# A change to a kernel

A Trainium2 kernel in Tile. Each change is traced through the code before it is run; then its result is given, and at the end why.

## The inputs

From the reference program:

~~~python
D_MODEL = 2048
BATCH = 1
SEQ = 512
DEPTH = 1
CTX_LEN = 256
GRID_W = 64
CHUNK = 128
EPS = 1e-6
ADA_CHUNKS = 6
R_HEADS = 8
R_DK = 64
R_DV = 128
R_QK = R_HEADS * R_DK
R_WIDTH = R_HEADS * R_DV
ROPE_BASE = 10000.0
M_HEADS = 4
M_DK = 128
M_DV = 256
M_QK = M_HEADS * M_DK
M_WIDTH = M_HEADS * M_DV
M_CONV = 3
M_N_GATES = 2 * 2 * M_HEADS
P_HEADS = 8
P_NKEYS = 128
P_EXPERTS = P_NKEYS * P_NKEYS
P_DQ = 256
P_TOPK = 16
P_BLOCK = 128
IN_SPLITS = (R_QK, R_QK, R_WIDTH, R_WIDTH, M_QK, M_QK, M_WIDTH, M_WIDTH, M_N_GATES, D_MODEL, D_MODEL)
IN_COLS = 2 * R_QK + 2 * R_WIDTH + 2 * M_QK + 2 * M_WIDTH + M_N_GATES + 2 * D_MODEL
kernel_name = 'hybrid_retention_mlstm_peer_dit'
_drawn_inputs = setup_inputs
def setup_inputs(seed: int = 0) -> dict:
    key = jax.random.key(seed)
    ks = jax.random.split(key, 24)
    f32 = jnp.float32
    def nrm(k, shape, scale):
        return jax.random.normal(k, shape, f32) * scale
    x = nrm(ks[0], (BATCH, SEQ, D_MODEL), 1.0)
    c = nrm(ks[1], (BATCH, D_MODEL), 1.0)
    ctx = nrm(ks[2], (BATCH, CTX_LEN, D_MODEL), 1.0)
    c_ctx = nrm(ks[3], (D_MODEL,), 1.0)
    w_ada = nrm(ks[4], (DEPTH, D_MODEL, ADA_CHUNKS * D_MODEL), D_MODEL ** -0.5)
    b_ada = nrm(ks[5], (DEPTH, ADA_CHUNKS * D_MODEL), 0.02)
    norm1_g = 1.0 + nrm(ks[6], (DEPTH, D_MODEL), 0.02)
    w_in = nrm(ks[7], (DEPTH, D_MODEL, IN_COLS), D_MODEL ** -0.5)
    decay_logit = jnp.log(2.0 ** (5.0 + jnp.arange(R_HEADS, dtype=f32)) - 1.0)
    ret_decay = decay_logit[None, None, :] + nrm(ks[8], (DEPTH, 2, R_HEADS), 0.05)
    m_conv = nrm(ks[9], (DEPTH, M_CONV, 2 * M_QK), M_CONV ** -0.5)
    gate_base = jnp.stack([jnp.zeros((M_HEADS,), f32), jnp.linspace(3.0, 6.0, M_HEADS, dtype=f32)])
    m_gate_bias = gate_base[None, None] + nrm(ks[10], (DEPTH, 2, 2, M_HEADS), 0.1)
    w_ret_out = nrm(ks[11], (DEPTH, R_WIDTH, D_MODEL), R_WIDTH ** -0.5)
    w_mlstm_out = nrm(ks[12], (DEPTH, M_WIDTH, D_MODEL), M_WIDTH ** -0.5)
    w_out = nrm(ks[13], (DEPTH, D_MODEL, D_MODEL), D_MODEL ** -0.5)
    norm2_g = 1.0 + nrm(ks[14], (DEPTH, D_MODEL), 0.02)
    peer_query = nrm(ks[15], (DEPTH, D_MODEL, P_HEADS * P_DQ), D_MODEL ** -0.5)
    peer_keys = nrm(ks[16], (DEPTH, P_HEADS, 2, P_NKEYS, P_DQ // 2), (P_DQ // 2) ** -0.5)
    peer_down = nrm(ks[17], (DEPTH, P_EXPERTS, D_MODEL), D_MODEL ** -0.5)
    peer_up = nrm(ks[18], (DEPTH, P_EXPERTS, D_MODEL), P_HEADS ** -0.5)
    final_g = 1.0 + nrm(ks[19], (D_MODEL,), 0.02)
    return {'x': x, 'c': c, 'ctx': ctx, 'c_ctx': c_ctx, 'w_ada': w_ada, 'b_ada': b_ada,
            'norm1_g': norm1_g, 'w_in': w_in, 'ret_decay': ret_decay, 'm_conv': m_conv,
            'm_gate_bias': m_gate_bias, 'w_ret_out': w_ret_out, 'w_mlstm_out': w_mlstm_out,
            'w_out': w_out, 'norm2_g': norm2_g, 'peer_query': peer_query, 'peer_keys': peer_keys,
            'peer_down': peer_down, 'peer_up': peer_up, 'final_g': final_g}
def setup_inputs(seed=0):
    import zlib
    import numpy as np
    out = dict(_drawn_inputs(seed))
    spreads = {}
    factors = {'norm1_g': 3.253, 'norm2_g': 2.921, 'final_g': 2.904}
    for name, (base, spread) in spreads.items():
        noise = np.random.default_rng([zlib.crc32(name.encode()), seed]).standard_normal(out[name].shape)
        drawn = base * np.exp(spread * noise) if base else spread * noise
        out[name] = jnp.asarray(drawn.astype(out[name].dtype))
    for name, factor in factors.items():
        out[name] = (out[name] * factor).astype(out[name].dtype)
    return out
~~~

## The kernel

This version passes the check below. Parts that the changes do not touch are left out, as marked.

~~~python
from contextlib import contextmanager
import numpy as np
import concourse.bass as bass
import concourse.bacc as bacc
import concourse.tile as tile
from concourse import mybir
F32 = mybir.dt.float32
F32R = mybir.dt.float32r
I32 = mybir.dt.int32
U32 = mybir.dt.uint32
AF = mybir.ActivationFunctionType
OP = mybir.AluOpType
# ... lines 13 to 16 left out
P = 128
D = 2048
KT = D // P
T = 512
TB = T // P
TC = 256
EPS = 1e-6
RH, RDK, RDV = 8, 64, 128
MH, MDK, MDV = 4, 128, 256
# ... lines 26 to 78 left out
def pack(i):
# ... lines 80 to 87 left out
    a["wada_s"] = f(wa[:, :D].reshape(8, 2, P, 4, 512).transpose(3, 0, 2, 1, 4).reshape(4, 8, P, 1024))
    a["wada_r"] = f(wa[:, D:].T.reshape(5 * KT, P, 2, D // 2).transpose(0, 2, 1, 3))
# ... lines 90 to 93 left out
    gp = np.zeros((D, P), wi.dtype)
# ... lines 95 to 107 left out
    a["conv"] = f(i["m_conv"][0].reshape(3, 8, P).transpose(2, 1, 0).reshape(P, 24))
    for n, k in (("wro", "w_ret_out"), ("wmo", "w_mlstm_out")):
        a[n] = f(i[k][0].reshape(8, P, KT, P).transpose(2, 1, 0, 3).reshape(KT, P, 1024))
    for n, k in (("wo", "w_out"), ("wq", "peer_query")):
        a[n] = f(i[k][0].reshape(2, 8, P, KT, P).transpose(3, 0, 2, 1, 4).reshape(KT, 2, P, 1024))
    a["keys"] = f(i["peer_keys"][0].reshape(16, NKEY, P).transpose(2, 0, 1))
    dn = i["peer_down"][0]
    a["dn"] = f(dn.reshape(P, P, 2, 8, P).transpose(0, 2, 4, 3, 1).reshape(P, 2, P, 1024))
    a["dnr"] = f(dn)
    up = i["peer_up"][0]
    a["up"] = f(up)
    a["upt"] = f(up.reshape(P // GRP, GRP, P, 8, 256).transpose(0, 3, 2, 1, 4).reshape(P // GRP, 8, P, 1024))
# ... lines 120 to 130 stand in the diff
X1_BUFS = 8
# ... lines 132 to 143 stand in the diff
for _j in range(4):
    for _c in range(_j, 4):
        VAR[_j, _c] = len(VAR)
V_MX, V_M, V_A, V_Z = 10, 14, 18, 22
NVAR = 24
class K:
    def __init__(self, nc, tc, a, out, dbg=None, upto="end"):
        self.nc, self.tc, self.a, self.out, self.dbg, self.upto = nc, tc, a, out, dbg, upto
        self.V, self.S, self.G, self.TE, self.SY = nc.vector, nc.scalar, nc.gpsimd, nc.tensor, nc.sync
    todo, LATE = (), 7
    mixing, STEPS = None, (3, 11)
    def dump(self, name, ap):
        if self.dbg is not None:
            self.dbg(name, ap)
    @contextmanager
    def weights(self, raw, ws):
        with self.tc.tile_pool(name="wpool", bufs=1, reuse_waits="tile") as p:
            self.wp, self.nraw, self.nws = p, raw, ws
            yield
    @contextmanager
    def psum(self, mix=0):
        with self.tc.tile_pool(name="psum", bufs=1, space=PSUM, reuse_waits="tile") as p:
            self.psp, self.mix = p, mix
            yield
    def ps(self, name="acc"):
        return self.psp.tile([P, T], F32, tag="ps", name=name, bufs=8 - self.mix)
    def pm(self, name):
        return self.psp.tile([P, T], F32, tag="mx", name=name, bufs=self.mix) if self.mix else self.ps(name)
    def pg(self, name, dt=F32, shape=None):
        return self.pgp.tile(shape or [P, T], dt, tag="pg", name=name)
    def raw(self, src):
        r = self.wp.tile([P, 1024], F32, tag="raw", name="raw", bufs=self.nraw)
        self.SY.dma_start(r, src)
        return r
    def weight(self, src):
        with self.tc.high_priority(offset=AHEAD):
            r = self.raw(src)
            w = self.wp.tile([P, 2, 1024], F32R, tag="ws", name="ws", bufs=self.nws)
            self.S.copy(w[:, 0], r)
            self.V.tensor_sub(w[:, 1], r, w[:, 0].bitcast(F32))
        return w
    def split(self, hi, lo, src):
        self.S.copy(hi, src)
        self.V.tensor_sub(lo, src, hi.bitcast(F32))
    def mm3(self, out, l, r, start, stop):
        mm = self.TE.matmul
# ... lines 190 to 192 left out
    def flush(self):
        todo, self.todo = self.todo, []
        for f in todo:
            f()
    def tjob(self, srcs, targets, nk=KT, order=range(8)):
        n = 0
        for u, src in enumerate(srcs):
            w = self.weight(src)
            for k8 in order if u else range(8):
                if n == self.LATE:
                    self.flush()
                if n in self.STEPS and self.mixing:
                    next(self.mixing, None)
                c = slice(k8 * P, (k8 + 1) * P)
                for ps, rhs in targets:
                    self.last = self.mm3(ps, (w[:, 0, c], w[:, 1, c]), rhs(u * 8 + k8), n == 0, n == nk - 1)
                n += 1
    def tt(self, name, j, targets):
        i = TT_BASE[name] + j
        self.tjob([self.a["wt"][i, 0], self.a["wt"][i, 1]], targets)
# ... lines 213 to 225 stand in the diff
        ps = self.ps("ss")
        for b in range(n):
            self.TE.matmul(ps[:, b:b + 1], lhsT=sums[:, b * P:(b + 1) * P], rhs=self.ones[:, 0:1], start=True, stop=True)
        v, r, t = (pool.tile([P, n], F32, name=f"{x}{n}", bufs=1) for x in ("rmsv", "rmsr", "rmst"))
        V.tensor_scalar(v, ps[:, :n], 1.0 / D, EPS, OP.mult, OP.add)
        self.rstd(v, r, t)
        def spread():
            ps = self.ps("rows")
            self.rows(ps, lambda b: r[:, b:b + 1], n)
            self.S.copy(out, ps[:, :n * P])
        if late is None:
            spread()
        else:
            late.append(spread)
    def run(self):
        tc, a = self.tc, self.a
        with tc.tile_pool(name="cst", bufs=1) as cp, tc.tile_pool(name="dram", bufs=1, space=DRAM) as dp:
            self.cp, self.dp = cp, dp
            cst = cp.tile([P, NCP], F32, name="cst")
            self.SY.dma_start(cst, a["const"][:, :NCP])
            self.ident = cst[:, C_ID:C_ID + P]
            self.iota = cst[:, C_IO:C_IO + P]
            self.ones = cst[:, C_ONE:C_ONE + P]
            self.iota16 = cst[:, C_IA:C_IA + 16]
            self.gn = cp.tile([P, 3, KT], F32, name="gn")
            self.SY.dma_start(self.gn, a["gn"])
            self.bada = cp.tile([P, 6 * KT], F32, name="bada")
            self.SY.dma_start(self.bada, a["bada"])
            self.ada = cp.tile([P, 4 * KT], F32, name="ada")
            self.r2 = cp.tile([P, T], F32, name="r2")
            with self.weights(RAW_BUFS, WS_BUFS):
                with tc.tile_pool(name="pgb", bufs=PG_BUFS, reuse_waits="tile") as pgp:
# ... lines 258 to 263 left out
    def phase_b(self):
        tc, a, V, S, TE, SY, G = self.tc, self.a, self.V, self.S, self.TE, self.SY, self.G
# ... lines 266 to 268 left out
        tl = lambda n, sh, dt=F32: bp.tile(sh, dt, name=n, bufs=1)
# ... lines 270 to 272 left out
        SY.dma_start(cc, a["cc"])
# ... lines 274 to 283 left out
        tl_r = lambda n, sh, dt=F32: bp.tile(sh, dt, name=n, bufs=3)
        def vout(acc, nh, dv, name):
            res = []
            for b in range(6):
                mean = tl_r("mean", [P, 4])
                V.tensor_reduce(mean[:, :nh], acc[b].rearrange("p (h d) -> p h d", h=nh), AX.X, OP.add)
                V.tensor_scalar(mean[:, :nh], mean[:, :nh], -1.0 / dv, None, OP.mult)
# ... lines 291 to 303 left out
        SY.dma_start(cb, a["const"][:, NCP:C_TF])
        def table(c):
            t = self.pg("tab")
            SY.dma_start(t, a["const"][:, c:c + T])
            return t
        def spill(t, name):
            o = self.dp.tile([P, T], F32, name=name)
            SY.dma_start(o, t)
            return o
        def fetch(o):
            t = self.pg("fetch")
            SY.dma_start(t, o)
            return t
        cctx = tc.tile_pool(name="crp", bufs=1, reuse_waits="tile")
        crp = cctx.__enter__()
        cr = crp.tile([P, 2, D], F32, name="cr")
        for q in range(4):
            for w in range(2):
                ps = self.ps("rows")
                self.rows(ps, lambda b: cc[:, 4 * q + b, w:w + 1])
                S.copy(cr[:, w, q * 512:(q + 1) * 512], ps)
        mod = tl("mod", [P, KT, 4])
# ... lines 326 to 336 stand in the diff
            if u == 7:
                row = self.pg("row")
                S.copy(row[0:2], ps[0:2])
                ps = self.ps("adat")
                for q in range(4):
                    TE.transpose(ps[:, 2 * q:2 * q + 2], row[0:2, q * P:(q + 1) * P], self.ident[0:2, 0:2])
                V.tensor_tensor(mod[:, 4 * n:4 * n + 4, 0:2], ps[:, :8].rearrange("p (q w) -> p q w", w=2),
                                self.bada[:, 4 * n:4 * n + 4].unsqueeze(2).to_broadcast([P, 4, 2]), OP.add)
        gb1 = tl("gb1", [P, KT])
# ... lines 346 to 352 stand in the diff
                                           accum_out=mp[:, k, w, hf:hf + 1])
            V.scalar_tensor_tensor(mod[:, k, 2:4], mp[:, k, :, 0], gb1[:, k:k + 1], mp[:, k, :, 1], op0=OP.add, op1=OP.add)
            V.tensor_scalar(mod[:, k, 2:4], mod[:, k, 2:4], self.gn[:, 0, k:k + 1], None, OP.mult)
        X = [self.pg("x") for _ in range(KT)]
# ... lines 357 to 392 stand in the diff
        hcx = lambda k: HC[k]
        mg = {}
        def gates(kts):
            if not mg:
                mg[0], mg[1] = self.ps("gx"), self.ps("gc")
            for kt in kts:
                u, k8 = divmod(kt, 8)
                if k8 == 0:
                    mg["w"] = self.weight(a["wt"][TT_BASE["mg"], u])
                w, c = mg["w"], slice(k8 * P, (k8 + 1) * P)
                for ps, rhs in ((mg[0], H), (mg[1][:, :TC], HC)):
                    self.mm3(ps, (w[:, 0, c], w[:, 1, c]), rhs[kt], kt == 0, kt == KT - 1)
        for k in range(KT):
            if k < 12:
                for u in (2 * (k % 4), 2 * (k % 4) + 1):
                    shift(k // 4 + 1, u)
            if k + lead < KT:
                scale(k + lead)
# ... lines 411 to 413 left out
            for x, r, w, h, l in ((X[k], rx, 0, hi, lo), (C[k], rc[:, :TC], 1, hc[:, 0], hc[:, 1])):
                V.scalar_tensor_tensor(x, x, s1[:, w:w + 1], r, op0=OP.mult, op1=OP.mult)
                S.activation(h, x, AF.Identity, bias=sh[:, w:w + 1])
                V.scalar_tensor_tensor(l, x, sh[:, w:w + 1], h.bitcast(F32), op0=OP.add, op1=OP.subtract)
# ... lines 418 to 421 left out
            elif k == 15:
# ... lines 423 to 430 left out
        SY.dma_start(gbi, a["gb"][0:64])
        SY.dma_start(gbf, a["gb"][64:128])
        px, pc = mg[0], mg[1]
        L = TC + T
        gctx = tc.tile_pool(name="gsc", bufs=1, reuse_waits="tile")
        gp = gctx.__enter__()
        gt = lambda n, sh: gp.tile(sh, F32, name=n, tag=n)
        GI, GF = gt("GI", [64, L]), gt("GF", [64, L])
# ... lines 439 to 443 left out
        V.tensor_scalar(GI, GI, gbi, None, OP.add)
        V.tensor_scalar(GF, GF, gbf, None, OP.add)
        t1, t2, t3 = gt("g1", [64, L]), gt("g2", [64, L]), gt("g3", [64, L])
        V.scalar_tensor_tensor(t1, GF, -1.0, GF, op0=OP.mult, op1=OP.max)
        S.activation(t1, t1, AF.Exp, scale=-1.0)
        V.tensor_scalar(t2, t1, 1.0, None, OP.add)
        V.tensor_scalar(t3, t2, -1.0, None, OP.add)
# ... lines 451 to 455 left out
        V.scalar_tensor_tensor(GF, GF, 0.0, t2, op0=OP.min, op1=OP.subtract)
        zero = gt("zero", [64, P])
# ... lines 458 to 460 left out
        for c in range(6):
            V.tensor_tensor_scan(ch(t1, c), self.ones[0:64], ch(GF, c), 0.0, OP.mult, OP.add)
        V.tensor_sub(GI, GI, t1)
        for c in range(6):
            V.tensor_tensor_scan(ch(t2, c), ch(GI, c), zero, m[:, c - 1:c] if c else 0.0, OP.max, OP.add)
# ... lines 466 to 468 left out
        sc = tl("sc", [64, 16])
        be = lambda c: ch(b_, c)[:, P - 1:P]
        for c in range(3):
            V.tensor_copy(sc[:, c:c + 1], be(2 + c))
        V.tensor_add(sc[:, 3:5], sc[:, 0:2], sc[:, 1:3])
        V.tensor_add(sc[:, 5:6], sc[:, 3:4], sc[:, 2:3])
        mctx = m[:, 1:2]
        V.tensor_copy(sc[:, 6:7], mctx)
        for c, k in ((1, 0), (2, 3), (3, 5)):
            V.tensor_add(sc[:, 6 + c:7 + c], mctx, sc[:, k:k + 1])
        V.tensor_sub(sc[:, 11:12], be(1), mctx)
        V.tensor_add(sc[:, 10:11], sc[:, 11:12], be(0))
# ... lines 481 to 483 left out
        for j in range(4):
            for c in range(j, 4):
                var.append((u_, 2 + j, None if c == j else sc[:, pre[c - j] + j:pre[c - j] + j + 1], OP.add, len(var), len(var)))
        for base, src, s0, op in ((V_MX, mx_, None, None), (V_M, mt_, None, None), (V_A, mx_, 6, OP.subtract)):
            for c in range(4):
                var.append((src, 2 + c, None if s0 is None else sc[:, s0 + c:s0 + c + 1], op, base + c, base + 3 - c))
        for c in range(2):
            var.append((u_, c, sc[:, 10 + c:11 + c], OP.add, V_Z + c, V_Z + 1 - c))
        def columns(g0):
            Rt = [self.pg("rt") for _ in range(2)]
            rv = lambda lo, hi, v: Rt[v // 4][lo:hi, (v % 4) * P:(v % 4 + 1) * P]
            for src, c, s_, op, vf, vb in var:
                for lo, hi, v in ((0, 32, vf), (32, 64, vb)):
# ... lines 497 to 502 left out
                    if s_ is None:
# ... lines 504 to 507 left out
            for v in range(8):
                TE.transpose(ps[:, v * 64:(v + 1) * 64], rv(0, 64, v), self.ident[0:64, 0:64])
            V.tensor_copy(cols[:, g0:g0 + 8], ps.rearrange("p (v d h) -> p v d h", v=8, d=2)[:, :, :, 0:4])
        cw = tl("cw", [P, 8, 3])
        SY.dma_start(cw, a["conv"].rearrange("p (j k) -> p j k", k=3))
        def conv(ps, n, o, j, scale):
            S.activation(o, ps, AF.Copy, scale=cw[:, j, 1:2])
            V.scalar_tensor_tensor(o[:, 1:n], ps[:, 0:n - 1], cw[:, j, 0:1], o[:, 1:n], op0=OP.mult, op1=OP.add)
            V.scalar_tensor_tensor(o[:, 0:n - 1], ps[:, 1:n], cw[:, j, 2:3], o[:, 0:n - 1], op0=OP.mult, op1=OP.add)
            S.activation(o, o, AF.Silu)
            if scale:
                V.tensor_scalar(o, o, scale, None, OP.mult)
        MK, MQ = [], []
        kn = [self.pg("kn") for _ in range(2)]
        def natural(j, kc, kn):
            ps = self.ps("ktp")
            for c in range(2):
                TE.transpose(ps[:, c * P:(c + 1) * P], kc[:, c * P:(c + 1) * P], self.ident)
            for c in range(2):
                S.copy(kn[c][:, j * P:(j + 1) * P], ps[:, c * P:(c + 1) * P])
        for j in range(4):
# ... lines 529 to 535 left out
            self.todo.append(lambda j=j, kc=kc: natural(j, kc, kn))
            if j:
                self.todo.append(lambda j=j: columns(8 * (j - 1)))
        nst = tl("nst", [P, 2, MH])
        kw = {}
        def key_state():
            S.activation(cols[:, V_M:V_M + 8], cols[:, V_M:V_M + 8], AF.Exp, scale=-1.0)
# ... lines 543 to 545 left out
            for d in range(2):
                for c in range(2):
                    kw[d, c] = t = self.pg("kw")
                    V.tensor_tensor(t.rearrange("p (h e) -> p h e", h=MH), kn[c].rearrange("p (h e) -> p h e", h=MH),
                                    cols[:, V_Z + c, d, :].unsqueeze(2).to_broadcast([P, MH, MDK]), OP.mult)
                for h in range(MH):
                    for c in range(2):
                        TE.matmul(pn[:, d * MH + h:d * MH + h + 1], lhsT=kw[d, c][:, h * MDK:(h + 1) * MDK],
                                  rhs=self.ones[:, 0:1], start=c == 0, stop=c == 1)
            V.tensor_copy(nst, pn[:, :2 * MH].rearrange("p (d h) -> p d h", d=2))
        self.todo.append(key_state)
        def mstate(h2):
            for d in range(2):
                ps = self.ps("cst")
                for h in (2 * h2, 2 * h2 + 1):
                    hs = slice((h % 2) * MDV, (h % 2 + 1) * MDV)
                    for c in range(2):
                        TE.matmul(ps[:, hs], lhsT=kw[d, c][:, h * MDK:(h + 1) * MDK], rhs=MV[h2][4 + c][:, hs],
                                  start=c == 0, stop=c == 1)
                S.copy(mst[:, d, 2 * h2:2 * h2 + 2, :], ps.rearrange("p (h e) -> p h e", h=2))
        MV = []
        for h2 in range(2):
# ... lines 568 to 570 left out
            self.todo.append(lambda h2=h2: mstate(h2))
        sw, cos, sin = cbv(C_SW), table(C_COS), table(C_SIN)
        def rotary(ps, scale, dst, name):
            o, t = self.pg("rot"), self.pg("rott")
            S.activation(o, ps, AF.Copy, scale=scale)
# ... lines 576 to 651 left out
        def mlstm(h):
# ... lines 653 to 657 left out
            for d in range(2):
                bc = self.pm("bcm")
# ... lines 660 to 685 left out
            for d in range(2):
                t = self.pg("dsum")
                js = range(4) if d == 0 else range(3, -1, -1)
# ... lines 689 to 739 left out
        sctx = tc.tile_pool(name="ssc", bufs=2, reuse_waits="tile")
# ... lines 741 to 745 left out
        def retention(h):
# ... lines 747 to 756 left out
            st = sp.tile([P, 896], F32, name="st")
# ... lines 758 to 761 left out
            hs = slice(64 * (h % 2), 64 * (h % 2) + 64)
# ... lines 763 to 786 left out
        def steps():
# ... lines 788 to 831 left out
        def gated(name, func, j, y, rcol):
# ... lines 833 to 838 left out
            bc = self.pm("bcr")
            self.rows(bc, rcol)
            V.tensor_mul(g, g, bc)
            self.dump(f"{name}{j}", g)
            return g
        def halves(g):
            hi, lo = self.pg("yhi", F32R), self.pg("ylo", F32R)
            self.split(hi, lo, g)
# ... lines 847 to 855 left out
        for j in range(KT):
            ms = []
            for n, wk, y in (("gr", "wro", "r"), ("gm", "wmo", "m")):
# ... lines 859 to 861 left out
                SY.dma_start(g, SG[n, j])
# ... lines 863 to 870 left out
    def phase_c(self):
        a, V, S, TE, SY = self.a, self.V, self.S, self.TE, self.SY
        self.X1 = self.dp.tile([KT, P, T], F32, name="x1")
        M, ss = self.M, self.pg("ss")
        for j in range(KT):
# ... lines 876 to 878 left out
            SY.dma_start(x, a["xT"][j])
            V.scalar_tensor_tensor(x, ps, self.ada[:, j:j + 1], x, op0=OP.mult, op1=OP.add)
            S.dma_start(self.X1[j], x)
            sq = self.pg("sq") if j else ss
            S.activation(sq, x, AF.Square)
            if j:
                V.tensor_add(ss, ss, sq)
            self.dump(f"x1{j}", x)
        self.first = [[self.weight(a["wq"][p, u]) for p in range(2)] for u in range(2)]
        self.rms_rows(self.r2, ss, self.cp)
    def phase_d(self):
        tc = self.tc
        rt = dict(reuse_waits="tile")
        with tc.tile_pool(name="d0", bufs=1, **rt) as d0:
            self.d0 = d0
            with tc.tile_pool(name="d1", bufs=2, **rt) as d1, tc.tile_pool(name="d1x", bufs=X1_BUFS, **rt) as d1x:
                self.select(d1, d1x)
            with tc.tile_pool(name="d1b", bufs=2, **rt) as d1:
                self.gating(d1)
            with tc.tile_pool(name="d2", bufs=1, **rt) as d2:
                self.experts(d2)
    def select(self, d1, d1x):
        a, V, S, TE, SY, d0 = self.a, self.V, self.S, self.TE, self.SY, self.d0
        sh2, s2 = self.ada[:, KT:2 * KT], self.ada[:, 2 * KT:3 * KT]
        X = []
        for k in range(KT):
            with self.tc.high_priority(offset=5000 if k < X1_BUFS else AHEAD - 200):
                x = d1x.tile([P, T], F32, name="x1")
                SY.dma_start(x, self.X1[k])
            X.append(x)
        keys = d1.tile([P, 16, NKEY], F32, name="keys", bufs=1)
        SY.dma_start(keys, a["keys"])
        self.h2n = d0.tile([P, D], F32, name="h2n", tag="h2n")
        self.HF = []
        def natural(k, xs):
            ps = self.ps("h2t")
            for i, x in enumerate(xs):
                TE.transpose(ps[:, i * P:(i + 1) * P], x, self.ident)
            S.copy(self.h2n[:, k * P:(k + len(xs)) * P], ps)
        for k, x in enumerate(X):
            V.scalar_tensor_tensor(x, x, s2[:, k:k + 1], self.r2, op0=OP.mult, op1=OP.mult)
            h = d0.tile([P, 2, T], F32R, name="h2", bufs=KT)
            S.activation(h[:, 0], x, AF.Identity, bias=sh2[:, k:k + 1])
            V.scalar_tensor_tensor(h[:, 1], x, sh2[:, k:k + 1], h[:, 0].bitcast(F32), op0=OP.add, op1=OP.subtract)
            self.HF.append((h[:, 0], h[:, 1]))
            if k % 4 == 0:
                xn = d1.tile([P, 4, P], F32, name="xn")
            S.activation(xn[:, k % 4], x[:, :P], AF.Identity, bias=sh2[:, k:k + 1])
            if k % 4 == 3:
                self.todo.append(lambda k=k, xn=xn: natural(k - 3, [xn[:, i] for i in range(4)]))
        self.HD = [(h[:, P:], l[:, P:]) for h, l in self.HF]
        self.HS = []
        sel = d0.tile([P, TB, 3, P_H, 16], F32, name="sel")
        self.sel = sel
        self.eid = d0.tile([P, P_H, 16], I32, name="eid")
        def score(j, q, val, idx):
            ps = self.ps("sc")
            for b in range(TB):
                TE.matmul(ps[:, b * P:(b + 1) * P], lhsT=q[:, b * P:(b + 1) * P], rhs=keys[:, j], start=True, stop=True)
            s_ = d1.tile([P, TB, NKEY], F32, name="score")
            S.copy(s_, ps.rearrange("p (b k) -> p b k", b=TB))
# ... lines 940 to 942 left out
        def pick(h, sv, si, sf):
            V.tensor_copy(sf, si)
            cand = d1.tile([P, TB, 16, 16], F32, name="cand")
            V.tensor_tensor(cand, sv[:, 0].unsqueeze(3).to_broadcast([P, TB, 16, 16]),
                            sv[:, 1].unsqueeze(2).to_broadcast([P, TB, 16, 16]), OP.add)
            bv = d1.tile([P, TB, 16], F32, name="bv")
            bj = d1.tile([P, 3, TB, 16], U32, name="bj")
            bf = d1.tile([P, 2, TB, 16], F32, name="bf")
# ... lines 951 to 955 left out
            for p in range(2):
                oh = d1.tile([P, TB, 16, 16], F32, name="oh")
                V.tensor_tensor(oh, self.iota16.unsqueeze(1).to_broadcast([P, TB * 16, 16]).rearrange("p (b k) x -> p b k x", b=TB),
                                bf[:, p].unsqueeze(3).to_broadcast([P, TB, 16, 16]), OP.is_equal)
                V.tensor_tensor(oh, oh, sf[:, p].unsqueeze(2).to_broadcast([P, TB, 16, 16]), OP.mult)
                V.tensor_reduce(sel[:, :, p, h], oh, AX.X, OP.add)
            gt = d1.tile([P, TB, 16], F32, name="gt")
            V.tensor_tensor(gt, bv, bv[:, :, 0:1].to_broadcast([P, TB, 16]), OP.subtract)
            S.activation(gt, gt, AF.Exp)
            sm = d1.tile([P, 2, TB], F32, name="sm")
            V.tensor_reduce(sm[:, 0], gt, AX.X, OP.add)
            V.reciprocal(sm[:, 1], sm[:, 0])
            V.tensor_tensor(sel[:, :, 2, h], gt, sm[:, 1].unsqueeze(2).to_broadcast([P, TB, 16]), OP.mult)
            ef = d1.tile([P, 16], F32, name="ef")
            V.scalar_tensor_tensor(ef, sel[:, 0, 0, h], float(NKEY), sel[:, 0, 1, h], op0=OP.mult, op1=OP.add)
            V.tensor_copy(self.eid[:, h], ef)
        for h in range(P_H):
            sv = d1.tile([P, 2, TB, 16], F32, name="sv")
            si = d1.tile([P, 2, TB, 16], U32, name="si")
            sf = d1.tile([P, 2, TB, 16], F32, name="sf")
# ... lines 976 to 984 left out
            for p in range(2):
# ... lines 986 to 991 left out
                q = d1.tile([P, T], F32, name="q")
                S.copy(q, ps)
                self.todo.append(lambda j=j, p=p, q=q, sv=sv, si=si: score(j, q, sv[:, p], si[:, p]))
            self.todo.append(lambda x=(h, sv, si, sf): pick(*x))
            for i in range(len(self.HS), NE_HEAD * (h + 1) // P_H):
                self.spilled(i)
        for i in range(len(self.HS), NE_SEL):
# ... lines 999 to 1001 left out
        V = self.V
        V.max(val[:, 0:8], x)
        V.max_index(idx[:, 0:8], val[:, 0:8], x)
        V.match_replace(x, val[:, 0:8], x, -3.0e38)
        V.max(val[:, 8:16], x)
        V.max_index(idx[:, 8:16], val[:, 8:16], x)
    def hidden(self, i):
        ps = self.ps("hid")
        self.tjob([self.a["dn"][i, 0], self.a["dn"][i, 1]], [(ps[:, :ND], lambda k: self.HD[k])])
        t = self.d0.tile([P, ND], F32, name="hf", bufs=4)
        self.S.activation(t, ps[:, :ND], AF.Gelu)
        return t
    def gating(self, d1):
# ... lines 1015 to 1066 stand in the diff
                done += 1
        for _ in jobs:
            pass
    def spill_steps(self, tiles):
        for i in tiles:
            ps = self.ps("hid")
            for u in range(2):
                w = self.weight(self.a["dn"][i, u])
                for k8 in range(8):
                    kt = u * 8 + k8
                    c = slice(k8 * P, (k8 + 1) * P)
                    self.mm3(ps[:, :ND], (w[:, 0, c], w[:, 1, c]), self.HD[kt], kt == 0, kt == KT - 1)
                    if kt < KT - 1:
                        yield
            f = self.d0.tile([P, ND], F32, name="hf", bufs=4)
            self.S.activation(f, ps[:, :ND], AF.Gelu)
            t = self.dp.tile([P, ND], F32, name=f"hs{i}")
            self.SY.dma_start(t, f)
            self.HS.append(t)
            yield
    def spilled(self, i):
        t = self.dp.tile([P, ND], F32, name=f"hs{i}")
        self.SY.dma_start(t, self.hidden(i))
        self.HS.append(t)
    def experts(self, d2):
        a, V, S, TE, SY, G, d0 = self.a, self.V, self.S, self.TE, self.SY, self.G, self.d0
        dots = d0.tile([P, P], F32, name="dots")
        wts = d0.tile([P, P], F32, name="wts")
        eid = self.eid.rearrange("p h k -> p (h k)")
        gates = self.sel[:, 0, 2].rearrange("p h k -> p (h k)")
        gacc = d0.tile([P, D], F32, name="gacc", tag="h2n")
        slots = []
        def rows(src, s_):
            r = d2.tile([P, D], F32, name="row", bufs=ROW_BUFS)
            i = G.indirect_dma_start(out=r, out_offset=None, in_=src,
                                     in_offset=bass.IndirectOffsetOnAxis(ap=eid[:, s_:s_ + 1], axis=0))
            self.tc.add_manual_dep(i.ins, self.last.ins.name, PACE, reason="pace of the gathers")
            return r
        def down(s_, r):
            V.scalar_tensor_tensor(r, r, 1.0, self.h2n, op0=OP.mult, op1=OP.mult, accum_out=dots[:, s_:s_ + 1])
# ... lines 1107 to 1109 left out
        def up(s_, r):
            if s_ == 0:
                V.tensor_scalar(gacc, r, wts[:, 0:1], None, OP.mult)
            else:
                V.scalar_tensor_tensor(gacc, r, wts[:, s_:s_ + 1], gacc, op0=OP.mult, op1=OP.add)
        slots = [(f, w, s_) for f, w in ((down, a["dnr"]), (up, a["up"])) for s_ in range(P)]
        late = []
        NG = P // GRP
        pac = [self.ps("pac") for _ in range(NPA)]
        x2 = [d2.tile([P, ND], F32, name="acc", bufs=KT - NPA) if k >= NPA else None for k in range(KT)]
        done = 0
        def gather(n):
            nonlocal done
            done += n
            while slots and 256 - len(slots) < 256 * done // SPAN:
                row()
        def row():
            if slots:
                f, w, s_ = slots.pop(0)
                late.append((f, s_, rows(w, s_)))
# ... lines 1130 to 1133 left out
        ssd = d2.tile([P, ND], F32, name="ssd")
        xg = xd = None
        def residuals(k0):
            t = d2.tile([P, 4, ND], F32, name="x1d", tag="row", bufs=ROW_BUFS)
            SY.dma_start(t, self.X1[k0:k0 + 4, :, P:].rearrange("k p t -> p k t"))
            return t
        def add_residuals(k0, t):
            for k in range(4):
                x = x2[k0 + k]
                V.scalar_tensor_tensor(x, x, gt2[:, k0 + k:k0 + k + 1], t[:, k], op0=OP.mult, op1=OP.add)
        def end0():
# ... lines 1145 to 1147 left out
            xg = d2.tile([P, KT, P], F32, name="xg", tag="row", bufs=ROW_BUFS)
            SY.dma_start(xg, self.X1[:, :, :P].rearrange("k p t -> p k t"))
        def end1():
            t = residuals(NPA)
            def more():
                add_residuals(NPA, t)
                t2 = residuals(NPA + 4)
                self.todo.append(lambda: add_residuals(NPA + 4, t2))
            self.todo.append(more)
# ... lines 1157 to 1161 left out
        def end3():
            for k in range(0, KT, 4):
                ps = self.ps("gtp")
                for i in range(4):
                    TE.transpose(ps[:, i * P:(i + 1) * P], gacc[:, (k + i) * P:(k + i + 1) * P], self.ident)
                for i in range(k, k + 4):
                    V.scalar_tensor_tensor(xg[:, i], ps[:, (i - k) * P:(i - k + 1) * P], gt2[:, i:i + 1], xg[:, i],
                                           op0=OP.mult, op1=OP.add)
                sq = d2.tile([P, T], F32, name="sqg", bufs=1) if k else self.r2
# ... lines 1171 to 1174 left out
                V.tensor_add(self.r2[:, :P], self.r2[:, :P], self.r2[:, i * P:(i + 1) * P])
        rg = d2.tile([P, P], F32, name="rg")
        def end4():
            self.rms_rows(rg, self.r2[:, :P], d2, self.todo)
        def end5():
            self.flush()
            for k in range(KT):
                V.scalar_tensor_tensor(xg[:, k], xg[:, k], self.gn[:, 2, k:k + 1], rg, op0=OP.mult, op1=OP.mult)
            SY.dma_start(self.out[:, :P].rearrange("(k p) t -> p k t", p=P), xg)
        def final(k, ps, x):
            V.scalar_tensor_tensor(x2[k], ps[:, :ND], gt2[:, k:k + 1], x, op0=OP.mult, op1=OP.add)
            sq = d2.tile([P, ND], F32, name="sqd", bufs=2) if k else ssd
# ... lines 1187 to 1217 stand in the diff
                    c = slice(j * 256 + d_ % 2 * P, j * 256 + (d_ % 2 + 1) * P)
# ... lines 1219 to 1225 stand in the diff
                for d_ in range(NPA):
                    x2[d_] = d0.tile([P, ND], F32, name="hf", bufs=4)
                    final(d_, pac[d_], xd[:, d_])
            for u in range(8):
                if g == NG - 1 and u in END:
                    (end4, end5)[END.index(u)]()
                if u >= NPA // 2:
                    w = self.weight(a["upt"][g, u])
                    for d_ in (2 * u, 2 * u + 1):
                        ps = self.ps("upp")
                        part(w, d_, ps, range(GRP))
                        if g == 0:
                            V.tensor_copy(x2[d_], ps[:, :ND])
                        elif g < NG - 1:
                            V.tensor_add(x2[d_], x2[d_], ps[:, :ND])
                        else:
                            final(d_, ps, x2[d_])
                gather(UP if (g + 1) * GRP > NE else UP0)
        r = self.r2[:, :ND]
        self.rms_rows(r, ssd, d2)
        for k in range(KT):
            V.scalar_tensor_tensor(x2[k], x2[k], self.gn[:, 2, k:k + 1], r, op0=OP.mult, op1=OP.mult)
            SY.dma_start(self.out[k * P:(k + 1) * P, P:], x2[k])
def kernel(**inputs):
# ... lines 1250 to 1253 left out
    out = nc.dram_tensor("out_t", (D, T), F32, kind="ExternalOutput").ap()
# ... lines 1255 to 1257 left out
    return np.ascontiguousarray(r.results[0]["out_t"].T).reshape(1, T, D)
~~~

## The check

Each version is built for the chip and then run in the instruction-level simulator with its race detector on. The run must end, and the outputs must be finite and agree with the reference within bounds. A version can fail by a data race, a semaphore race, a deadlock, NaN or inf, wrong values, a read of memory that it has not written, or a refusal by the build. The simulator fills memory that was never written with NaN and refuses most reads of bytes that still belong to an earlier tile. Tile gives a tile its slot at its first write; tiles of one tag take their slots in the order in which the code first writes them, while other ready work may be reordered; a deadlock over slots is found when the kernel is built. The race detector takes semaphore waits and drains, with what follows from them, as order. Queue order serves between TensorE's matmuls and transposes, except in the row-tile case below; on another engine it does not order a compute instruction's write after an earlier compute instruction's read, whatever the distance. It also counts as data races, when nothing orders them, two engines on one PSUM bank and 32-partition quadrant, reads included; two matmuls from different row tiles of one tiling mode into one bank and quadrant; and two Pool instructions in which different Q7 cores both read or both write the same 16 partitions, the cores being counted from each operand's start partition. A wait on an engine's compute instruction covers its earlier compute instructions. Most reads of SBUF or PSUM bytes last written under another tensor's name are refused, padding included.

## Change 1, to the kernel above

~~~diff
--- before.py
+++ after.py
@@ -120,11 +120,16 @@
     a["const"] = constants()
     a["strip"] = strips()
     return a
-RAW_BUFS, WS_BUFS = 5, 4
+RAW_BUFS, WS_BUFS = 7, 3
+RS_BUFS = 0
 AHEAD = 400
 PG_BUFS = 58
 MIX = 5
-FIRST_X, FIRST_S = (3, 7), ()
+LEAD = 1
+POOL = 1
+R_HIGH = 100
+FIRST_S = {1: (0,), 2: (1,), 3: (2,), 4: (3,), 5: (4,)}
+SH = ((), (0,), (1,), (2,), (3,), (4,), (), (5,))
 P_H = 8
 LATER, LAST = range(8, 12), (4, 5, 6, 7, 0, 1, 2, 3)
 ROW_BUFS = 2
@@ -132,12 +137,16 @@
 NPA = 4
 NE_HEAD, NE_SEL = 16, 18
 NE_PRE, NE_POST = 1, 2
+OT = 8
+OB = 2
+OA = 1
 ND = T - P
 GRP = 4
-NE = 40
+NE = 36
 HID, UP, UP0 = 20, 10, 6
 SPAN = (P - NE - GRP + 1) * HID + ((P - NE) // GRP - 1) * 8 * UP + NE // GRP * 8 * UP0
 LAG = 1
+FORE = 1
 SOON = 60
 END = (4, 6)
 VAR = {}
@@ -213,13 +222,14 @@
     def rows(self, out, col, n=TB):
         for b in range(n):
             self.TE.transpose(out[:, b * P:(b + 1) * P], col(b).to_broadcast([P, P]), self.ident)
-    def rstd(self, v, out, tmp):
+    def rstd(self, v, out, tmp, eng=None):
+        e = eng or self.V
         self.S.sqrt(tmp, v)
         self.V.reciprocal(out, tmp)
-        self.V.tensor_mul(tmp, out, out)
-        self.V.tensor_mul(tmp, tmp, v)
-        self.V.tensor_scalar(tmp, tmp, -0.5, 1.5, OP.mult, OP.add)
-        self.V.tensor_mul(out, out, tmp)
+        e.tensor_mul(tmp, out, out)
+        e.tensor_mul(tmp, tmp, v)
+        e.tensor_scalar(tmp, tmp, -0.5, 1.5, OP.mult, OP.add)
+        e.tensor_mul(out, out, tmp)
     def rms_rows(self, out, sums, pool, late=None):
         V = self.V
         n = sums.shape[1] // P
@@ -326,11 +336,11 @@
         mp = tl("mp", [P, KT, 2, 2])
         mst = tl("mst", [P, 2, MH, MDV])
         acc = {}
-        def shift(n, u):
+        def shift(n, u, r=None):
             if u == 0:
                 acc["ada"] = self.ps("ada")
             ps = acc["ada"]
-            r = self.raw(a["wada_s"][n, u])
+            r = r if r is not None else self.raw(a["wada_s"][n, u])
             for k2 in range(2):
                 TE.matmul(ps[0:2], lhsT=cc[:, 2 * u + k2, :], rhs=r[:, k2 * 512:(k2 + 1) * 512],
                           start=u == 0 and k2 == 0, stop=u == 7 and k2 == 1)
@@ -346,7 +356,11 @@
         V.tensor_scalar(gb1, self.bada[:, KT:2 * KT], 1.0, None, OP.add)
         def scale(k):
             for hf in range(2):
-                r = self.raw(a["wada_r"][k, hf])
+                if RS_BUFS:
+                    r = crp.tile([P, 1024], F32, tag="rs", name="rs", bufs=RS_BUFS)
+                    SY.dma_start(r, a["wada_r"][k, hf])
+                else:
+                    r = self.raw(a["wada_r"][k, hf])
                 for w in range(2):
                     o = mst[:, hf].rearrange("p h e -> p (h e)") if w == 0 else r
                     V.scalar_tensor_tensor(o, r, 1.0, cr[:, w, hf * 1024:(hf + 1) * 1024], op0=OP.mult, op1=OP.mult,
@@ -357,36 +371,43 @@
         C2 = [self.pg("c", shape=[P, 2, TC]) for _ in range(KT // 2)]
         C = [C2[k // 2][:, k % 2] for k in range(KT)]
         sx, sc = self.pg("sx"), self.pg("sc")
-        for u in range(8):
-            if u in FIRST_S:
-                shift(0, u)
+        load = {}
         for u in range(8):
             for k in (2 * u, 2 * u + 1):
                 SY.dma_start(X[k], a["xT"][k])
             SY.dma_start(C2[u], a["cT"][2 * u:2 * u + 2].rearrange("k p t -> p k t"))
+            if u in FIRST_S:
+                for v in FIRST_S[u]:
+                    load[v] = self.raw(a["wada_s"][0, v])
+        for u in range(8):
             for k in (2 * u, 2 * u + 1):
                 for x, o in ((X[k], sx), (C[k], sc[:, :TC])):
                     sq = self.pg("sq")[:, :x.shape[1]] if k else o
                     S.activation(sq, x, AF.Square)
                     if k:
                         V.tensor_add(o, o, sq)
-            if u not in FIRST_S:
-                shift(0, u)
-            if u in FIRST_X:
-                scale(FIRST_X.index(u))
-        lead = len(FIRST_X)
+            for v in SH[u]:
+                shift(0, v, load.get(v))
+        lead = LEAD
         rv_, rr, rt_ = (tl(n, [P, 6]) for n in ("rsv", "rsr", "rst0"))
-        ps = self.ps("ss")
-        for b in range(6):
-            TE.matmul(ps[:, b:b + 1], lhsT=(sx if b < 4 else sc)[:, (b % 4) * P:(b % 4 + 1) * P], rhs=self.ones[:, 0:1],
-                      start=True, stop=True)
-        V.tensor_scalar(rv_, ps[:, :6], 1.0 / D, EPS, OP.mult, OP.add)
-        self.rstd(rv_, rr, rt_)
         rx, rc = self.pg("rx"), self.pg("rc")
-        for o, b0, n in ((rx, 0, 4), (rc, 4, 2)):
-            ps = self.ps("rows")
-            self.rows(ps, lambda b: rr[:, b0 + b:b0 + b + 1], n)
-            S.copy(o[:, :n * P], ps[:, :n * P])
+        with tc.high_priority(offset=R_HIGH):
+            ps = self.ps("ss")
+            for b in range(6):
+                last = TE.matmul(ps[:, b:b + 1], lhsT=(sx if b < 4 else sc)[:, (b % 4) * P:(b % 4 + 1) * P],
+                                 rhs=self.ones[:, 0:1], start=True, stop=True)
+            V.tensor_scalar(rv_, ps[:, :6], 1.0 / D, EPS, OP.mult, OP.add)
+            self.rstd(rv_, rr, rt_, self.G if POOL else V)
+            for o, b0, n in ((rx, 0, 4), (rc, 4, 2)):
+                ps = self.ps("rows")
+                self.rows(ps, lambda b: rr[:, b0 + b:b0 + b + 1], n)
+                S.copy(o[:, :n * P], ps[:, :n * P])
+        scale(0)
+        with tc.issue_after(last.ins):
+            for v in range(SH[-1][-1] + 1, 8):
+                shift(0, v, load.get(v))
+        for k in range(1, lead):
+            scale(k)
         rv0 = [self.ps("va") for _ in range(6)]
         H, HC = [], []
         hx = lambda k: H[k]
@@ -1015,52 +1036,59 @@
         a, V, S, TE, SY, d0 = self.a, self.V, self.S, self.TE, self.SY, self.d0
         BF = mybir.dt.bfloat16
         st = d1.tile([P, 3, ND], F32, name="st", bufs=1)
-        gh = d1.tile([P, 2, ND], F32R, name="gh", bufs=1)
+        sb = d1.tile([P, 5, ND], BF, name="sb", bufs=1)
         for b in range(1, TB):
             ps = self.ps("selt")
             for q in range(3):
                 TE.transpose(ps[:, q * P:(q + 1) * P], self.sel[:, b, q].rearrange("p h k -> p (h k)"), self.ident)
             V.tensor_copy(st[:, :, (b - 1) * P:b * P], ps[:, :3 * P].rearrange("p (q t) -> p q t", q=3))
-        self.split(gh[:, 0], gh[:, 1], st[:, 2])
-        gv = gh.bitcast(F32)
+        V.tensor_copy(sb[:, 0:3], st)
+        ga = st[:, 0]
+        V.tensor_copy(ga, sb[:, 2])
+        for q in (3, 4):
+            V.tensor_sub(st[:, 2], st[:, 2], sb[:, q - 1])
+            V.tensor_copy(sb[:, q], st[:, 2])
         self.GD = self.dp.tile([ND // 32, P, P, 32], F32, name="gd")
-        it = self.iota.unsqueeze(1).to_broadcast([P, 4, P])
+        it = d1.tile([P, P, OT], BF, name="it", bufs=1)
+        V.tensor_copy(it, self.iota.unsqueeze(2).to_broadcast([P, P, OT]))
         sgs, og = {}, {}
-        def onehot(s4):
-            n = 4 * s4
-            bc = lambda x: x[:, n:n + 4].unsqueeze(2).to_broadcast([P, 4, P])
-            o1 = d1.tile([P, 4, P], F32R, name="o1", bufs=3)
-            o2 = d1.tile([P, 4, P], F32, name="o2", bufs=2)
-            oh = d1.tile([P, 4, P], F32R, name="oh", bufs=3)
-            ol = d1.tile([P, 4, P], F32R, name="ol", bufs=3)
-            V.tensor_tensor(o1, it, bc(st[:, 0]), OP.is_equal)
-            V.tensor_tensor(o2, it, bc(st[:, 1]), OP.is_equal)
-            V.tensor_tensor(ol, o2, bc(gv[:, 1]), OP.mult)
-            for k in range(4):
-                S.activation(oh[:, k], o2[:, k], AF.Copy, scale=gv[:, 0, n + k:n + k + 1])
-            og[s4] = o1, oh, ol
+        def onehot(s8):
+            n = OT * s8
+            bc = lambda q: sb[:, q, n:n + OT].unsqueeze(1).to_broadcast([P, P, OT])
+            o = [d1.tile([P, P, OT], BF, name=f"o{q}", bufs=OB) for q in range(4)]
+            V.tensor_tensor(o[0], it, bc(0), OP.is_equal)
+            V.tensor_tensor(o[1], it, bc(1), OP.is_equal)
+            for q in (3, 2):
+                V.tensor_tensor(o[q], o[1], bc(q + 1), OP.mult)
+            if s8 % OA:
+                for k in range(OT):
+                    S.activation(o[1][:, :, k], o[1][:, :, k], AF.Copy, scale=ga[:, n + k:n + k + 1])
+            else:
+                V.tensor_tensor(o[1], o[1], bc(2), OP.mult)
+            og[s8] = o
         def outer(s4):
-            o1, oh, ol = og[s4]
+            o = og[4 * s4 // OT]
             c, t = divmod(4 * s4, 32)
             if t == 0:
                 sgs[c] = d1.tile([P, P, 32], F32, name="sg")
             ps = self.ps("gp")
             for k in range(4):
-                for q, w in enumerate((oh, ol)):
-                    TE.matmul(ps[:, k * P:(k + 1) * P], lhsT=w[:, k], rhs=o1[:, k], start=q == 0, stop=q == 1)
+                m = 4 * s4 % OT + k
+                for q in range(3):
+                    TE.matmul(ps[:, k * P:(k + 1) * P], lhsT=o[1 + q][:, :, m], rhs=o[0][:, :, m], start=q == 0, stop=q == 2)
             S.copy(sgs[c][:, :, t:t + 4], ps.rearrange("p (t i) -> p i t", t=4))
             if t == 28:
                 SY.dma_start(self.GD[c], sgs[c])
         steps = ND // 4
-        onehot(0)
-        onehot(1)
+        for s8 in range(OB - 1):
+            onehot(s8)
         jobs = self.spill_steps(range(NE_SEL, NE))
         for _ in range(NE_PRE * KT):
             next(jobs)
         nj, done = (NE - NE_SEL - NE_PRE - NE_POST) * KT, 0
         for s4 in range(steps):
-            if s4 + 2 < steps:
-                onehot(s4 + 2)
+            if 4 * s4 % OT == 0 and 4 * s4 // OT + OB - 1 < ND // OT:
+                onehot(4 * s4 // OT + OB - 1)
             outer(s4)
             while done < nj * (s4 + 1) // steps:
                 next(jobs)
@@ -1187,31 +1215,36 @@
             S.activation(sq, x2[k], AF.Square)
             if k:
                 V.tensor_add(ssd, ssd, sq)
+        gts = {}
+        def tile(i):
+            g, j = divmod(i, GRP)
+            if j == 0:
+                gts[g] = d2.tile([P, ND // 32, GRP, 32], F32, name="gt", bufs=1)
+                SY.dma_start(gts[g].rearrange("p c i t -> p c (i t)"),
+                             self.GD[:, :, g * GRP:(g + 1) * GRP, :].rearrange("c p i t -> p c (i t)"))
+            if i < NE:
+                t = d0.tile([P, ND], F32, name="hf", bufs=4)
+                SY.dma_start(t, self.HS[i])
+            else:
+                self.todo.append(lambda: gather(HID // 2))
+                t = self.hidden(i)
+                gather(HID // 2)
+            with self.tc.high_priority(offset=SOON):
+                tv = t.rearrange("p (c t) -> p c t", t=32)
+                V.tensor_tensor(tv, tv, gts[g][:, :, j], OP.mult)
+                w = d2.tile([P, 2, ND], F32R, name="hh", tag="hh", bufs=GRP + 2)
+                self.split(w[:, 0], w[:, 1], t)
+            return w
+        hs = []
         for g in range(NG):
-            gt = d2.tile([P, ND // 32, GRP, 32], F32, name="gt", bufs=1)
-            SY.dma_start(gt.rearrange("p c i t -> p c (i t)"),
-                         self.GD[:, :, g * GRP:(g + 1) * GRP, :].rearrange("c p i t -> p c (i t)"))
-            hh = []
-            for j in range(GRP):
-                if g == NG - 1 and j == 1:
+            for i in range(len(hs), min(GRP * (g + 1) + FORE, P)):
+                if g == NG - 1 and i % GRP == 1:
                     end0()
                     end1()
-                elif g == NG - 1 and j == 3:
+                elif g == NG - 1 and i % GRP == 3:
                     self.todo += [end3, end2]
-                i = g * GRP + j
-                if i < NE:
-                    t = d0.tile([P, ND], F32, name="hf", bufs=4)
-                    SY.dma_start(t, self.HS[i])
-                else:
-                    self.todo.append(lambda: gather(HID // 2))
-                    t = self.hidden(i)
-                    gather(HID // 2)
-                with self.tc.high_priority(offset=SOON):
-                    tv = t.rearrange("p (c t) -> p c t", t=32)
-                    V.tensor_tensor(tv, tv, gt[:, :, j], OP.mult)
-                    w = d2.tile([P, 2, ND], F32R, name="hh", tag="hh", bufs=GRP + 2)
-                    self.split(w[:, 0], w[:, 1], t)
-                hh.append(w)
+                hs.append(tile(i))
+            hh = hs[GRP * g:GRP * (g + 1)]
             def part(w, d_, ps, js):
                 own = d_ >= NPA
                 for j in js:
@@ -1219,7 +1252,7 @@
                     self.last = self.mm3(ps[:, :ND], (w[:, 0, c], w[:, 1, c]), (hh[j][:, 0], hh[j][:, 1]),
                                          j == 0 and (own or g == 0), j == GRP - 1 and (own or g == NG - 1))
             ws = [self.weight(a["upt"][g, u]) for u in range(NPA // 2)]
-            for js in (range(GRP - 1), (GRP - 1,)):
+            for js in (range(GRP - 1), (GRP - 1,)) if g == NG - 1 else (range(GRP),):
                 for d_ in range(NPA):
                     part(ws[d_ // 2], d_, pac[d_], js)
             if g == NG - 1:
~~~

### Trace

**Step 1. Hunks, in order.**
- Constants: tag `raw` 5→7, tag `ws` 4→3, `FIRST_S` becomes a dict, `SH`, `LEAD`, `POOL` and `R_HIGH` are new. `NE` 40→36, `OT`, `OB`, `OA`, `FORE` are new.
- `rstd`: four small operations may go to another engine.
- `shift`: takes a preloaded `raw` tile.
- `scale`: optional tag `rs`, off with `RS_BUFS = 0`.
- Start of phase b: early raw loads, reordered shifts, norm under high priority, `issue_after`.
- `gating`: bf16 one-hots, three matmuls per token, tiles `sb`, `it`, `o0`..`o3`.
- `experts`: `tile(i)` with a one-tile lookahead; tags `gt`, `hf`, `hh`.
- The split of the `pac` parts stays only in the last group.

**Step 2. Weight pool space.** Before: 5·4096 + 4·8192 = 53248 bytes. After: 7·4096 + 3·8192 = 53248. The pool does not grow.

**Step 3. Can three `ws` slots deadlock?** Phase c writes four: `self.first = [[self.weight(a["wq"][p, u]) for p in range(2)] for u in range(2)]`. The fourth first write needs the slot of (u=0, p=0). Its readers are query matmuls in `select`, in a left-out part. Those need `HF[0..7]`, `r2` and that weight, and none needs the fourth weight. Whether the hidden loop is u-outer or p-outer, the first weight is used up before the (u=1, p=1) weight is needed. The waiting `S.copy` must not hold up the other ScalarE work (`h[:, 0]`, the spread of `r2`). Other ready work may be reordered past it, and the raw copy of the fourth sits in one of seven `raw` slots. `experts` holds two in `ws` and streams a third. `gates` holds `mg["w"]` and leaves two to rotate. No cycle appears in printed lines; lines 411 to 430 and 976 to 991 are left out.

**Step 4. Shift indices.** `load` is filled at u=1..5 with v=0..4. `SH` runs shift 0 at u=1, 1 at u=2, up to 4 at u=5, nothing at u=6, and 5 at u=7 with `load.get(5)` None, so a fresh raw. Then `range(SH[-1][-1] + 1, 8)` is 6, 7. Every u from 0 to 7 occurs once and in order, so `start=u == 0 and k2 == 0` and the stop hold. `raw` writes in order: five loads, v=5, two for `scale(0)`, v=6, v=7. The eighth write takes v=0's slot, whose readers are the matmuls of u=1. That closes.

**Step 5. PSUM during the start.** `ada` stays open from shift 0 to shift 7 in one bank, while `ss` and two `rows` use others, then `adat`. `ss` has a bank of its own, so `start=True` in `ss` clears no bits of `ada`. The six `va` tiles come later and take released slots.

**Step 6. `issue_after(last.ins)`.** `last` is the b=5 `ss` matmul. It and the `ss` matmuls before it need `sx`, `sc` and `ones`, none made by shift 6 or 7. An edge from those shifts back to it cannot close a loop. ScalarE and VectorE instructions of `if u == 7` get no such edge, only their data dependencies.

**Step 7. LEAD = 1.** `scale(0)` precedes the k loop. At k=0 `scale(1)` is emitted and column 0 is read; at k=7 `scale(8)`; at k=15 nothing, as 16 < KT is false. Each `mod[:, k, 2:4]` is written before it is read. `mod[:, 0:4, 0:2]` comes from shift 7 before the loop; n=1 completes at k=3, ahead of k=4.

**Step 8. Pool operands.** `rv_`, `rr`, `rt_` are SBUF [128, 6] fp32 tiles. The only PSUM read, `ps[:, :6]`, remains on VectorE. All Pool operands start at partition 0, so each core meets only its own 16 partitions. Tile inserts the waits to VectorE and TensorE. The operations are plain multiply and multiply-add with immediates.

**Step 9. bf16 gating values.** `V.tensor_copy(sb[:, 0:3], st)` rounds indices 0..127 exactly. Is the gate lost to bf16? `sb[2]` is the high part, then `st[:, 2]` minus it goes to `sb[3]`, and the next remainder to `sb[4]`: three 8-bit pieces, about fp32 precision. `ga = st[:, 0]` overwrites the first index plane, but after its copy into `sb`, and no later read uses `st[:, 0]` as index. With `OA = 1`, `s8 % 1` is 0, so the ScalarE branch never runs.

`o[3] = o[1]*sb[4]` and `o[2] = o[1]*sb[3]` read the pure one-hot before `o[1] = o[1]*sb[2]`. The loop `(3, 2)` precedes that in-place write. Lhs is index-1 one-hots, rhs index-0, as before. Both matmul operands are bf16 with a 16-byte column step; the output is fp32. Each `start=q == 0` clears bits in the bank, but earlier k groups have finished, so their data stays.

**Step 10. One-hot rotation.** `onehot(0)` first. s4=0 makes 1, uses og[0]; s4=1 uses og[0]; s4=2 makes 2 in slot 0, whose readers are s4=0, 1. s4=92 makes 47; s4=94 asks 48 < 48 and stops; s4=95 uses og[47], m = 4..7. Space falls: old `gh` plus one-hots 25600 bytes, new `sb`, `it`, `o` 22272.

**Step 11. Spilled tiles.** `spill_steps(range(18, 36))` gives 288 steps: 16 before, nj = 15·16 = 240, 32 after. `HS` reaches 36 entries, and `if i < NE` reads 0..35.

**Step 12. Lookahead.** g=0 makes tiles 0..4, g=1 makes 5..8, g=30 makes 121..124, g=31 makes 125..127. `i % GRP == 1` fires at 125 and `== 3` at 127, as before. Does `hh` with six slots suffice? Tiles 0..5 fill it; tile 6 needs tile 0's slot, freed by g=0's parts, emitted earlier. `gts[g+1]` has one slot: its DMA waits for the readers of tiles 4g..4g+3, all emitted before tile 4g+4. `hs[GRP * g:GRP * (g + 1)]` picks the right four.

**Step 13. Gathers before `end0`.** The `row` tag is reused by `xg`. SPAN = 89·20 + 22·80 + 9·48 = 3972. Emitted before 125: tiles 36..124 are 89·20, g=9..30 are 22·80, g=0..8 are 9·48. The sum is equal, so all 256 rows are popped. The early tile 124 changes the order only.

**Step 14. `pac` parts.** `range(GRP)` gives j=0..3 once for each d_; start only at g=0, stop only at g=31. The sums are the same. The local name `tile` shadows the module only inside `experts`, where printed uses are pool methods.

**Step 15. Weighing.** No fault was met. The riskiest new access is the fourth `self.first` weight with three `ws` slots; it closes because `first[0][0]` is consumed without the fourth. Next is the mixed fp32/bf16 VectorE arithmetic in `gating`, with each operand in SBUF at its own dtype. The forecast is a pass, with residual risk in the left-out query loop.

Verdict before the run: it passes the check (chance of passing: 85 in 100).

### Result

The version passed the check.

## Why change 1 passed

A near version was refused by the build:

~~~text
ValueError: Not enough space for pool "d1b" with 66.25 kb per partition, max_allocated=0 in MemoryType.SB. There was 65.875 kb per partition left
  Pool allocated at kernel.py:916
  line 1283, in kernel: K(nc, tc, {k[3:]: v for k, v in aps.items()}, out).run()
  line 251, in run: with tc.tile_pool(name="cst", bufs=1) as cp, tc.tile_pool(name="dram", bufs=1, space=DRAM) as dp:
~~~

From that version to this one (the hunks that bear on the fault; 2 others are left out):

~~~diff
--- before.py
+++ after.py
@@ -139,12 +139,13 @@
 NE_PRE, NE_POST = 1, 2
 OT = 8
-OB = 3
-OA = 100
+OB = 2
+OA = 1
 ND = T - P
 GRP = 4
-NE = 40
+NE = 36
 HID, UP, UP0 = 20, 10, 6
 SPAN = (P - NE - GRP + 1) * HID + ((P - NE) // GRP - 1) * 8 * UP + NE // GRP * 8 * UP0
 LAG = 1
+FORE = 1
 SOON = 60
 END = (4, 6)
@@ -1080,6 +1081,6 @@
                 SY.dma_start(self.GD[c], sgs[c])
         steps = ND // 4
-        onehot(0)
-        onehot(1)
+        for s8 in range(OB - 1):
+            onehot(s8)
         jobs = self.spill_steps(range(NE_SEL, NE))
         for _ in range(NE_PRE * KT):
@@ -1087,6 +1088,6 @@
         nj, done = (NE - NE_SEL - NE_PRE - NE_POST) * KT, 0
         for s4 in range(steps):
-            if 4 * s4 % OT == 0 and 4 * s4 // OT + 2 < ND // OT:
-                onehot(4 * s4 // OT + 2)
+            if 4 * s4 % OT == 0 and 4 * s4 // OT + OB - 1 < ND // OT:
+                onehot(4 * s4 // OT + OB - 1)
             outer(s4)
             while done < nj * (s4 + 1) // steps:
~~~

The riskiest place is the size of `d1b`, where the change adds three-piece bf16 one-hots, and `OB = 2` keeps it inside.

Per partition:
- `st` is 4608 bytes, `sb` 3840, `it` 2048.
- Two `sg` slots are 32768.
- Each of the four tags `o0` to `o3` costs 2048 per slot.

With `OB = 2` the tags take 16384, total 59648 bytes, 58.25 KiB. With the near version's `OB = 3` they take 24576, total 67840 bytes: exactly the "66.25 kb" of the message, against 65.875 left. The two totals differ only by that slot per tag. The rule is the builder's space check, stated by the message.

Two slots come here with a shorter lookahead. `range(OB - 1)` makes only `onehot(0)` first, and the loop makes `4 * s4 // OT + OB - 1`. At `s4 = 2`, `onehot(2)` takes slot 0 after both users of `og[0]`, at `s4` 0 and 1, are emitted. The old fixed `+ 2` with two slots would ask for that slot before those reads (not run).

The values hold because `sb[:, 2]`, `sb[:, 3]` and `sb[:, 4]` carry the gate in three bf16 pieces, and `for q in (3, 2)` reads `o[1]` before it is scaled in place.

On a chip. No chip run of this version is shown, and a pass in the simulator leaves that open.

The trace in hindsight. The reasons given match the code. Step 10 decided the case: the old `gh` and one-hots are 3072 + 22528 = 25600 bytes, the new `sb`, `it` and `o` 3840 + 2048 + 16384 = 22272, and the rotation fits two slots. Steps 9 and 11 to 13 recount correctly: 288 = 16 + 240 + 32 steps, and SPAN 1780 + 1760 + 432 = 3972.



Step 3 rested partly on left-out lines, the query loop and part of the gates; step 5 also assumes the unprinted setting of `mix`. The pass settles for the checker that three `ws` slots neither deadlock nor starve `self.first`, and that the Pool arithmetic is accepted.

To carry over. When a rewrite changes one-hot tile sizes and slot counts together, add up the pool in bytes as slots times size per tag, and check that each reused slot's readers do not need the write that waits for that slot.
